# A change to a kernel

A Trainium2 kernel in raw Bass. Each change is traced through the code before it is run; then its result is given, and at the end why.

## The inputs

From the reference program:

~~~python
D_MODEL = 1024
BATCH = 1
SEQ = 256
DEPTH = 2
CHUNK = 64
N_MIXERS = 2
N_SB_LAYERS = (DEPTH + 1) // 2
N_RG_LAYERS = DEPTH // 2
SB_HEADS = 16
SB_HEAD_DIM = D_MODEL // SB_HEADS
Q_BLOCK = 128
RG_WIDTH = D_MODEL
RG_BLOCKS = 16
RG_BLOCK_DIM = RG_WIDTH // RG_BLOCKS
RG_CONV = 4
RG_C = 8.0
D_FF = 4 * D_MODEL
EPS = 1e-6
DEPTH_2 = 1
N_META = 16
CONV_CH = 512
CONV_KERNEL = 31
RWKV_WIDTH = 512
RWKV_HEAD = 64
RWKV_HEADS = RWKV_WIDTH // RWKV_HEAD
RANK_W = 64
RANK_A = 64
RANK_G = 128
N_BRANCH = 2
SHIFT_TOTAL = 3 * RWKV_WIDTH + RANK_W + RANK_A + RANK_G
IN_SPLITS = [CONV_CH, 2 * CONV_CH, 2 * CONV_CH + SHIFT_TOTAL]
IN_TOTAL = 2 * CONV_CH + SHIFT_TOTAL + N_BRANCH * D_MODEL
RWKV_SPLITS = [RWKV_WIDTH, 2 * RWKV_WIDTH, 3 * RWKV_WIDTH, 3 * RWKV_WIDTH + RANK_W, 3 * RWKV_WIDTH + RANK_W + RANK_A]
PEER_HEADS = 8
PEER_NKEYS = 128
PEER_EXPERTS = PEER_NKEYS * PEER_NKEYS
PEER_DHALF = 128
PEER_TOPK = 16
TOK_BLOCK = 256
RMS_EPS = 1e-6
LN_EPS = 1e-5
GN_EPS = 64e-5
def setup_inputs(seed=0):
    out = dict(first_inputs(seed))
    for name, value in second_inputs(seed + 1).items():
        if name != "x":
            out[name + "_2"] = value
    return out
def setup_inputs(seed=0):
    import zlib
    import numpy as np
    out = dict(_drawn_inputs(seed))
    spreads = {}
    factors = {'rg_conv_b': 2.675,
     'rg_b_a': 53.542,
     'rg_b_x': 25.585,
     'g_mix_2': 3.629,
     'conv_b_2': 28.884,
     'conv_ln_g_2': 40.568,
     'conv_ln_b_2': 43.136,
     'w_up_2': 6.665,
     'k_k_2': 18.789,
     'k_a_2': 3.194,
     'gn_g_2': 49.368,
     'gn_b_2': 47.184,
     'g_ffn_2': 25.792,
     'g_final_2': 31.603}
    for name, (base, spread) in spreads.items():
        noise = np.random.default_rng([zlib.crc32(name.encode()), seed]).standard_normal(out[name].shape)
        drawn = base * np.exp(spread * noise) if base else spread * noise
        out[name] = __import__('jax').numpy.asarray(drawn.astype(out[name].dtype))
    for name, factor in factors.items():
        out[name] = (out[name] * factor).astype(out[name].dtype)
    return out
~~~

## The kernel

This version passes the check below. Parts that the changes do not touch are left out, as marked.

~~~python
import math
import concourse.bass as bass
from concourse import mybir
from contextlib import ExitStack
F32 = mybir.dt.float32
F32R = mybir.dt.float32r
U32 = mybir.dt.uint32
ALU = mybir.AluOpType
ACT = mybir.ActivationFunctionType
AX = mybir.AxisListType
P = 128
D = 1024
KT = D // P
SEQ = 256
META = 16
TOK = META + SEQ
# ... lines 17 to 20 left out
CK = 31
RW = 512
RT = RW // P
RH = RW // HD
CH = 64
NCH = 5
WT = NCH * CH
PADC = CH - META
# ... lines 29 to 32 left out
SEL = PH * TOPK
# ... lines 34 to 39 left out
GR = 16
# ... lines 41 to 47 left out
    def add(self, name, bank=None):
        b = self.n % BANKS if bank is None else bank
        self.n += 1
        self.at[name] = (self.n, b, self.uses[b])
        self.uses[b] += 1
# ... lines 53 to 57 left out
def make_plan():
    plan = Plan()
    for kt in range(KT):
        plan.add(f"xT{kt}")
    plan.add("par")
# ... lines 63 to 68 left out
        for tt in range(2):
# ... lines 70 to 87 left out
        plan.loop(f"up{layer}", 4, range(BANKS))
        plan.loop(f"down{layer}", 4, (0, 1), more=6)
    plan.add("ms4")
    plan.add("ms5")
# ... lines 92 to 101 stand in the diff
    for m in range(RT):
# ... lines 103 to 108 stand in the diff
        for s in range(3):
            plan.add(f"nat{s}_{tt}")
    for tt in range(3):
        for s in range(5 if tt else 3):
            for par in range(2):
                plan.add(f"mat{s}_{par}_{tt}")
    for lv in range(1, LEVELS):
        for tt in range(3):
            plan.add(f"Y{lv}_{tt}")
        for tt in range(3):
            if lv < LEVELS - 1:
                plan.add(f"XY{lv}_{tt}")
            plan.add(f"YX{lv}_{tt}")
    for tt in range(3):
# ... lines 123 to 129 left out
        if c:
            plan.add(f"OA_{c}")
            plan.add(f"OB_{c}")
    for m in range(RT):
# ... lines 134 to 143 stand in the diff
        plan.add(f"ya{m}")
    for m in range(KT):
        plan.add(f"wo2{m}")
    plan.add("ms6")
# ... lines 148 to 154 left out
    for tt in range(2):
# ... lines 156 to 164 left out
for _name, _count in (("qkv", 12), ("wo", 4), ("up0", 16), ("down0", 16), ("rg_in", 8), ("rg_o", 4),
                      ("up1", 16), ("down1", 16), ("w_rwkv", 7), ("w_conv", 4), ("w_gate", 8),
# ... lines 167 to 182 left out
def make_used_at(plan):
# ... lines 184 to 192 left out
    of("w_conv", *[f"{n}{m}" for n in ("val", "cg") for m in range(RT)])
    of("w_gate", *[f"gl{m}" for m in range(2 * KT)])
# ... lines 195 to 208 left out
def build(nc, x, norm_mix, norm_mlp, mlp_w1, mlp_w2, sb_w_qkv, sb_w_o, rg_w_in, rg_conv_w,
# ... lines 210 to 214 left out
    with ctx:
# ... lines 216 to 219 left out
        plan = make_plan()
# ... lines 221 to 224 left out
        xT = sb("xT", [P, KT, TOK])
        sq = sb("sq", [P, KT, TOK])
        hT = sq
        h_hl = [sb(f"h_{part}", [P, KT, TOK], F32R) for part in ("high", "low")]
        rs = sb("rs", [P, WT])
        rtmp = sb("rtmp", [P, WT])
        par = sb("par", [P, 320])
# ... lines 232 to 245 left out
        reset = sb("reset", [P, WT])
# ... lines 247 to 270 left out
        arena = sb("arena", [P, ARENA])
        def area(at, *shape):
            size = math.prod(shape)
            assert at + size <= ARENA, (at, shape)
            flat = arena[:, at:at + size]
            if len(shape) == 1:
                return flat
            if len(shape) == 2:
                return flat.rearrange("p (a b) -> p a b", b=shape[1])
            return flat.rearrange("p (a b c) -> p a b c", b=shape[1], c=shape[2])
# ... lines 281 to 289 left out
        rS, iS, aS, tS, mS = (area(14360 + 2048 * j, KT, SEQ) for j in range(5))
        bd = area(24600, 2, KT, P)
        U, gg, bonus = area(0, RT, CK - 1 + TOK), area(1208, RT, SEQ), area(2232, RT, SEQ)
        zf = area(3256, ZT, WT)
# ... lines 294 to 302 stand in the diff
        G1, G2, G3 = area(26406, 3, RH, CH), area(19512, 2, RH, CH), area(20536, 2, RH, CH)
        owk, Yc, Uc, ST = area(16440, RT, SEQ), area(17464, RH, CH), area(17976, RH, CH), area(18488, 2, RT, CH)
        cy = area(5816, RT, SEQ)
        GAB = area(21798, 2 * KT, SEQ)
        mix, mt2, ct = area(17464, KT, SEQ), area(19512, SEQ), area(19768, RT, SEQ)
# ... lines 308 to 337 left out
        consts_built, pool_chain, act_chain, dve_chain = map(sem, (
            "consts_built", "pool_chain", "act_chain", "dve_chain"))
# ... lines 340 to 353 left out
        zf_ready, kks_ready, lw_ready, kkn_ready, ksq_ready, lp_ready, p_ready, rk_ready, kb_ready = map(sem, (
            "zf_ready", "kks_ready", "lw_ready", "kkn_ready", "ksq_ready", "lp_ready", "p_ready",
# ... lines 356 to 358 left out
        cy_ready, csq_ready, cin_ready, cin_sig, yb_in, mix_ready = map(sem, (
            "cy_ready", "csq_ready", "cin_ready", "cin_sig", "yb_in", "mix_ready"))
# ... lines 361 to 367 left out
        def norm_cols(j):
            return slice(0, TOK) if j == 5 else slice(META, TOK)
        real = slice(META, TOK)
        block = ctx.enter_context(nc.Block())
        def wait_group(eng, name):
            n, b, _ = plan.at[name]
            eng.wait_ge(group_done, n)
            return bank[b]
        def free(name):
            return bank_free[plan.at[name][1]]
        def wait_out(eng, *names):
            for name in names:
                _, b, used = plan.at[name]
                eng.wait_ge(bank_free[b], used + 1)
# ... lines 382 to 392 left out
        def _(sp_):
            def load(s, src, kt, cols):
# ... lines 395 to 398 left out
                sp_.dma_start(dst, src).then_inc(w_loaded[s % RING], 16)
# ... lines 400 to 443 left out
        def _(pool):
            chain = [0]
            def link(ins):
                chain[0] += 1
                ins.then_inc(pool_chain, 1)
                pool.wait_ge(pool_chain, chain[0])
# ... lines 450 to 467 left out
            def split_low(first, count):
                for n in range(first, first + count):
                    pool.wait_ge(w_high, n + 1)
                    g.tensor_tensor(unit(n, 1), raw_unit(n), unit(n, 0).bitcast(F32),
                                    ALU.subtract).then_inc(w_split, 1)
            def split_low_mlp(layer):
                n0 = UNIT[f"up{layer}"]
                with pool.Fori(0, MLP_UNITS // 8, 1) as i:
                    for j in range(8):
                        pool.wait_ge(w_high, i * 8 + (n0 + j + 1))
                        g.tensor_tensor(unit(n0 + j, 1), raw_unit(n0 + j), unit(n0 + j, 0).bitcast(F32),
                                        ALU.subtract).then_inc(w_split, 1)
# ... lines 480 to 533 left out
            for tt in range(2):
                for which, table in ((0, expert_u), (1, expert_v)):
                    first = (2 * tt + which) * (SEL // GR)
# ... lines 537 to 540 left out
                    with pool.Fori(0, SEL // GR // 2, 1) as i:
                        for half in range(2):
# ... lines 543 to 547 left out
                            pool.wait_ge(eix_copied, i * 2 + (first + half + 1))
# ... lines 549 to 556 left out
        def _(act):
            chain = [0]
            a = nc.scalar
            def link(ins):
                chain[0] += 1
                ins.then_inc(act_chain, 1)
                act.wait_ge(act_chain, chain[0])
            act.dma_start(xnat, x[0].rearrange("(t p) n -> p t n", p=P)).then_inc(x_loaded, 16)
            act.dma_start(metanat[0:META, :], meta_tokens).then_inc(x_loaded, 16)
# ... lines 566 to 580 left out
            def split_high(count=1):
                for n in range(split[0], split[0] + count):
                    s = UNITS_OF[n][0]
                    act.wait_ge(w_loaded[s % RING], 16 * (s // RING + 1))
                    if n >= UNITS and n not in (range(UNIT["w_gate"], UNIT["w_gate"] + UNITS)):
                        act.wait_ge(group_done, used_at[n - UNITS])
                    a.activation(unit(n, 0), raw_unit(n), ACT.Copy).then_inc(w_high, 1)
                split[0] += count
            def split_mlp(layer):
                n0 = UNIT[f"up{layer}"]
                with act.Fori(0, MLP_UNITS // 8 - 1, 1) as i:
                    for n in range(n0 + UNITS, n0 + UNITS + 8):
# ... lines 593 to 595 left out
                        a.activation(unit(n0 + n % 8, 0), raw_unit(n), ACT.Copy).then_inc(w_high, 1)
                split[0] += MLP_UNITS - 8
                split_high(UNITS)
            def norm(j, whole=0, units=False, after=0):
                c = norm_cols(j)
                def high(kt):
                    act.wait_ge(h_whole, KT * H_AT[j] + kt + 1)
                    a.activation(h_hl[0][:, kt, c], xg[:, kt, :] if whole == 1 else hT[:, kt, c],
                                 ACT.Copy).then_inc(h_high, 1)
                for kt in range(KT):
                    if units:
                        split_high()
# ... lines 608 to 611 left out
                split_high(after)
# ... lines 613 to 618 left out
            split_high(UNITS)
            norm(0, whole=2)
            for m in range(KT):
                pb = wait_group(act, f"q{m}")
                split_high()
                a.activation(qT[:, m, :], pb[:, 0:SEQ], ACT.Copy, scale=HD ** -0.5).then_inc(free(f"q{m}"), 1)
            split_high(UNIT["wo"] - KT)
            a.preload_act_table_set("natural_log_exp_and_others")
            for i in range(HEADS + 1):
                if i < HEADS:
# ... lines 629 to 633 left out
                    link(a.activation(t, t, ACT.Exp, scale=-1.0))
                    a.activation(t, t, ACT.Ln, bias=1.0).then_inc(lnz_ready, 1)
                if i >= 1:
# ... lines 637 to 643 left out
                    a.activation(wexp[:, h % 2, :], bank[plan.at[f"z{h}"][1]][:, 0:384],
                                 ACT.Exp).then_inc(free(f"z{h}"), 1)
            norm(1, whole=1, units=True)
            split_mlp(0)
            wait_out(act, "par")
            lam = par[:, 12 * KT:13 * KT]
            link(a.activation(lamc[:, 0, :], lam, ACT.Abs))
            link(a.activation(lamc[:, 1, :], lamc[:, 0, :], ACT.Exp, scale=-1.0))
# ... lines 652 to 654 left out
            for m in range(KT):
                pb = wait_group(act, f"rg{m}")
                split_high()
                a.activation(xraw[:, m, CONV - 1:], pb[:, 0:SEQ], ACT.Copy).then_inc(free(f"rg{m}"), 1)
            for m in range(KT):
                pb = wait_group(act, f"rg{KT + m}")
                split_high()
                a.activation(gate[:, m, :], pb[:, 0:SEQ], ACT.Gelu_apprx_tanh).then_inc(free(f"rg{KT + m}"), 1)
            for m in range(KT):
                pb = wait_group(act, f"ri{m}")
                a.activation(rS[:, m, :], pb[:, 0:SEQ], ACT.Sigmoid,
                             bias=par[:, 10 * KT + m:10 * KT + m + 1]).then_inc(ri_ready, 1)
                a.activation(iS[:, m, :], pb[:, SEQ:2 * SEQ], ACT.Sigmoid,
                             bias=par[:, 11 * KT + m:11 * KT + m + 1]).then_inc(free(f"ri{m}"), 1)
            act.wait_ge(ri_ready, KT)
            act.wait_ge(lam_ready, 2)
            for m in range(KT):
                a.activation(aS[:, m, :], rS[:, m, :], ACT.Exp, scale=lamc[:, 4, m:m + 1]).then_inc(at_ready, 1)
                a.activation(tS[:, m, :], rS[:, m, :], ACT.Tanh, scale=lamc[:, 3, m:m + 1]).then_inc(at_ready, 1)
            act.wait_ge(m_ready, 1)
            a.activation(mS, mS, ACT.Sqrt).then_inc(mroot_ready, 1)
            for m in range(2):
                act.wait_ge(y_ready, m + 1)
                h4 = slice(4 * m, 4 * m + 4)
                a.activation(m_hl[0][:, h4, :], gate[:, h4, :], ACT.Copy).then_inc(gate_high, 1)
            norm(3, whole=1, units=True)
            split_mlp(1)
            norm(4, after=UNITS)
            norm(5, whole=2)
            act.wait_ge(zf_ready, 1)
            for m in range(ZT):
# ... lines 686 to 698 stand in the diff
            for m in range(RT):
                pb = wait_group(act, f"wp{m}")
                a.activation(ld[:, m, :], pb[:, 0:WT], ACT.Sigmoid,
                             bias=par[:, 268 + m:269 + m]).then_inc(free(f"wp{m}"), 1)
            for m in range(RT):
# ... lines 704 to 716 stand in the diff
                    pb = wait_group(act, f"nat{s_}_{tt}")
                    a.activation(nat[s_][0:n, tt, :], pb[0:n, :], ACT.Copy,
                                 scale=-1.0 if s_ == 2 else 1.0).then_inc(free(f"nat{s_}_{tt}"), 1)
            for lv in range(1, LEVELS):
                for tt in range(3):
                    n = CH if tt == 0 else P
                    pb = wait_group(act, f"Y{lv}_{tt}")
                    a.activation(Y[0:n, tt].rearrange("p h s -> p (h s)"), pb[0:n, :],
                                 ACT.Copy).then_inc(free(f"Y{lv}_{tt}"), 1)
            for tt in range(3):
                n = CH if tt == 0 else P
                pb = wait_group(act, f"GV_{tt}")
                a.activation(G1[0:n, tt].rearrange("p h s -> p (h s)"), pb[0:n, :], ACT.Copy).then_inc(free(f"GV_{tt}"), 1)
            for c in range(NCH):
                p0 = CH * ((c - 1) % 2) if c else 0
                pb = wait_group(act, f"U_{c}")
                a.activation(Uc[p0:p0 + CH].rearrange("p h v -> p (h v)"), pb[p0:p0 + CH, :], ACT.Copy).then_inc(free(f"U_{c}"), 1)
                if c:
                    pb = wait_group(act, f"OA_{c}")
                    a.activation(owk[:, :, (c - 1) * CH:c * CH],
                                      pb[:, 0:RT * CH].rearrange("p (q t) -> p q t", t=CH), ACT.Copy).then_inc(free(f"OA_{c}"), 1)
            act.wait_ge(owk_ready, 1)
# ... lines 739 to 756 stand in the diff
                    split_high()
                act.wait_ge(mix_ready, m + 1)
                a.activation(h_hl[0][:, m, real], mix[:, m, :], ACT.Copy).then_inc(mix_high, 1)
            norm(6, whole=2, units=True)
            for m in range(2 * PH):
                pb = wait_group(act, f"pq{m}")
                if m < 2 * PH - UNITS:
                    split_high()
                a.activation(pq[:, m, :], pb[:, 0:SEQ], ACT.Copy).then_inc(free(f"pq{m}"), 1)
            for tt in range(2):
                for dst, nm in ((fnat, "xn"), (hnat, "hn")):
                    for m in range(2):
                        pb = wait_group(act, f"{nm}{tt}_{m}")
                        a.activation(dst[:, tt, 512 * m:512 * (m + 1)], pb[:, :], ACT.Copy).then_inc(free(f"{nm}{tt}_{m}"), 1)
            for tt in range(2):
                for m in range(4):
                    act.wait_ge(gsel_ready, 4 * tt + m + 1)
                    g3 = gsel[:, tt, 2 * TOPK * m:2 * TOPK * (m + 1)]
                    a.activation(g3, g3, ACT.Exp).then_inc(gsel_exp, 1)
# ... lines 776 to 785 left out
        def _(dve):
            chain = [0]
            v = nc.vector
            def link(ins):
                chain[0] += 1
                ins.then_inc(dve_chain, 1)
                dve.wait_ge(dve_chain, chain[0])
            def mark(ins):
                chain[0] += 1
                ins.then_inc(dve_chain, 1)
            def settle():
                dve.wait_ge(dve_chain, chain[0])
            def pc(i, m):
                return par[:, i * KT + m:i * KT + m + 1]
            def pr(i, m):
                return par[:, 256 + RT * i + m:257 + RT * i + m]
            def norm(j, gain=None, dst=hT):
# ... lines 803 to 812 left out
                for kt in range(KT):
                    ins = v.scalar_tensor_tensor(dst[:, kt, c], xT[:, kt, c], pc(gain, kt), rs[:, 0:n],
# ... lines 815 to 818 left out
            def low(j, whole):
                for kt in range(KT):
                    dve.wait_ge(h_high, KT * H_AT[j] + kt + 1)
                    v.tensor_tensor(h_hl[1][:, kt, norm_cols(j)], whole[:, kt, :],
                                    h_hl[0][:, kt, norm_cols(j)].bitcast(F32), ALU.subtract).then_inc(h_ready, 1)
# ... lines 824 to 834 left out
            for kt in range(KT):
                pb = wait_group(dve, f"xT{kt}")
                link(v.tensor_copy(xT[:, kt, :], pb[:, 0:TOK]))
                dve.sem_inc(free(f"xT{kt}"), 1)
                dve.sem_inc(x_ready, 1)
            pb = wait_group(dve, "par")
            mark(v.tensor_copy(par[:, 0:15 * KT], pb[:, 0:15 * KT]))
# ... lines 842 to 844 left out
            dve.sem_inc(free("par"), 1)
# ... lines 846 to 854 left out
            for i in range(HEADS + 3):
# ... lines 856 to 867 left out
                if i >= 3 and i % 2 == 1:
# ... lines 869 to 872 left out
                    v.tensor_tensor(low_, pb[:, 0:SEQ], high.bitcast(F32), ALU.subtract).then_inc(free(f"o{q}"), 1)
            residual([f"wo{m}" for m in range(KT)], mlp_norm=1)
            def mlp(layer):
                n0, banks, used = plan.at[f"up{layer}"]
                with dve.Fori(0, 4, 1) as i:
                    for j in range(BANKS):
# ... lines 879 to 881 left out
                        t, u_ = utmp[:, j % 2, :], utmp[:, 2 + j % 2, :]
# ... lines 883 to 887 left out
                        v.tensor_tensor(u_, t, t, ALU.mult).then_inc(u_step, 1)
                        step(1)
                        v.tensor_copy(high, u_).then_inc(u_step, 1)
                        step(2)
                        v.tensor_tensor(low, u_, high.bitcast(F32), ALU.subtract).then_inc(u_step, 1)
# ... lines 893 to 903 left out
            link(v.tensor_scalar(lamc[:, 3, :], par[:, 12 * KT:13 * KT], -1.0, 0.0, ALU.mult, ALU.max))
# ... lines 905 to 927 left out
            for m in range(KT):
                mark(v.tensor_tensor_scan(rS[:, m, :], aS[:, m, :], iS[:, m, :], 0.0, ALU.mult, ALU.add))
            settle()
# ... lines 931 to 934 left out
            for m in range(2):
                h4 = slice(4 * m, 4 * m + 4)
                dve.wait_ge(gate_high, m + 1)
                v.tensor_tensor(m_hl[1][:, h4], gate[:, h4], m_hl[0][:, h4].bitcast(F32),
                                ALU.subtract).then_inc(y_split, 1)
# ... lines 940 to 944 left out
            chain[0] += 1
            mark(v.memset(U[:, :, 0:CK - 1], 0.0))
            mark(v.memset(zr[:, :, 0:1], 0.0))
            settle()
            dve.sem_inc(zf_ready, 1)
            norm(5, 13)
            for m in range(ZT):
                wait_out(dve, f"zr{m}")
                z = zf[:, m, PADC:]
                link(v.tensor_tensor(z, zr[:, m, 0:TOK], zr[:, m, 1:], ALU.subtract))
                mark(v.scalar_tensor_tensor(z, z, par[:, 296 + m:297 + m], zr[:, m, 1:], ALU.mult, ALU.add))
            settle()
            dve.sem_inc(zf_ready, 1)
            for m in range(RT):
                mark(v.tensor_scalar(kk[:, m, :], kZ[:, m, :], pr(5, m), None, ALU.mult))
# ... lines 960 to 967 stand in the diff
            wait_out(dve, *[f"kks{m}" for m in range(RT)])
            link(v.reciprocal(Bh, Bh))
            dve.sem_inc(kkn_ready, 1)
            wait_out(dve, *[f"wp{m}" for m in range(RT)])
            link(v.tensor_scalar(ld, ld, DECAY, None, ALU.mult))
            dve.wait_ge(consts_built, 3)
            for m in range(RT):
                mark(v.tensor_tensor_scan(LP[:, m, :], reset[:], ld[:, m, :], 0.0, ALU.mult, ALU.add))
            settle()
            dve.sem_inc(lp_ready, 1)
            link(v.tensor_tensor(ld, LP, ld, ALU.subtract))
            dve.sem_inc(lp_ready, 1)
            dve.wait_ge(ksq_ready, 1)
            link(v.tensor_tensor(kk, kk, Kh, ALU.mult))
            wait_out(dve, *[f"ap{m}" for m in range(RT)])
            for m in range(RT):
                mark(v.tensor_scalar(Bh[:, m, :], aa[:, m, :], pr(6, m), omka[:, m:m + 1], ALU.mult, ALU.add))
            settle()
            link(v.tensor_tensor(kZ, kZ, Bh, ALU.mult))
            link(v.tensor_tensor(Kh, rZ, kZ, ALU.mult))
            for m in range(RT):
# ... lines 989 to 997 stand in the diff
            wait_out(dve, *[f"bon{m}" for m in range(RT)])
            dve.wait_ge(p_ready, 1)
            mark(v.tensor_tensor(aa, aa, kk, ALU.mult))
            mark(v.tensor_tensor(rZ, rZ, Pd, ALU.mult))
            mark(v.tensor_tensor(kZ, kZ, Pi, ALU.mult))
            settle()
            mark(v.tensor_tensor(aa, aa, Pi, ALU.mult))
            mark(v.tensor_tensor(kk, kk, ld, ALU.mult))
            ends = Pd.rearrange("p m (c j) -> p (m c) j", j=CH)[:, :, CH - 1:CH]
            mark(v.tensor_copy(pend[:].rearrange("p m c -> p (m c)").unsqueeze(2), ends))
            settle()
            def chunks(t):
                return t.rearrange("p m (c j) -> p (m c) j", j=CH)
            pend_b = pend[:].rearrange("p m c -> p (m c)").unsqueeze(2).broadcast_to([P, RT * NCH, CH])
            mark(v.tensor_tensor(chunks(Kh), chunks(kZ), pend_b, ALU.mult))
# ... lines 1013 to 1018 stand in the diff
                for s_ in range(5 if tt else 3):
                    dst, mask = ((NT[0:n, tt], strict), (Nm[0:n, tt], lower), (G1[0:n, tt], strict),
                                 (G2[0:n, max(tt - 1, 0)], incl), (G3[0:n, max(tt - 1, 0)], nincl))[s_]
                    dst = dst.rearrange("p (q two) t -> p two q t", two=2)
                    for par_ in range(2):
                        pb = wait_group(dve, f"mat{s_}_{par_}_{tt}")
                        v.tensor_tensor(dst[:, par_], pb[0:n, 0:256].rearrange("p (q t) -> p q t", t=CH),
# ... lines 1026 to 1031 stand in the diff
                                       lvl[0:n, which, :].unsqueeze(1).broadcast_to([n, RH, CH]), ALU.mult)
            for tt in range(3):
                n = CH if tt == 0 else P
                eye_b = eye[0:n].unsqueeze(1).broadcast_to([n, RH, CH])
                for dst, src, which in ((X, Nm, 0), (XT, NT, LEVELS)):
                    link(block_of(dst, src, which, tt))
                    link(v.tensor_tensor(dst[0:n, tt], eye_b, dst[0:n, tt], ALU.subtract))
                link(block_of(MT, NT, LEVELS + 1, tt))
                dve.sem_inc(mt_ready, 1)
            for lv in range(1, LEVELS):
                for tt in range(3):
                    n = CH if tt == 0 else P
                    if lv < LEVELS - 1:
                        pb = wait_group(dve, f"XY{lv}_{tt}")
                        xx = X[0:n, tt].rearrange("p h s -> p (h s)")
                        v.tensor_tensor(xx, xx, pb[0:n, :], ALU.subtract).then_inc(free(f"XY{lv}_{tt}"), 1)
                    pb = wait_group(dve, f"YX{lv}_{tt}")
                    xx = XT[0:n, tt].rearrange("p h s -> p (h s)")
                    v.tensor_tensor(xx, xx, pb[0:n, :], ALU.subtract).then_inc(free(f"YX{lv}_{tt}"), 1)
# ... lines 1051 to 1056 stand in the diff
                tt = (c + 1) // 2
                p0 = CH * ((c - 1) % 2) if c else 0
                rows_ = slice(p0, p0 + CH)
                if c == 0:
# ... lines 1061 to 1070 left out
                if c:
                    link(v.tensor_tensor(new, old, pend[:, :, c:c + 1].broadcast_to([P, RT, CH]), ALU.mult))
                pb = wait_group(dve, f"S_{c}")
                pv = pb[:, 0:RT * CH].rearrange("p (q t) -> p q t", t=CH)
                if c:
                    link(v.tensor_tensor(new, new, pv, ALU.add))
                else:
# ... lines 1078 to 1089 stand in the diff
                link(v.tensor_tensor(owk[:, m, :], owk[:, m, :], pb[:, 0:SEQ], ALU.subtract))
                dve.sem_inc(free(f"gm{m}"), 1)
            link(v.tensor_tensor(osq, owk, owk, ALU.mult))
            dve.sem_inc(osq_ready, 1)
            for m in range(RT):
                pb = wait_group(dve, f"gv{m}")
                link(v.tensor_scalar(orr[:, m, :], pb[:, 0:SEQ], GN_EPS, None, ALU.add))
# ... lines 1097 to 1119 stand in the diff
                part = slice(RT * i, RT * (i + 1))
# ... lines 1121 to 1132 stand in the diff
            dve.sem_inc(free("lv"), 1)
            dve.sem_inc(csq_ready, 1)
            dve.wait_ge(rs_ready, RS_AT["ln"])
            link(v.tensor_tensor(cy, cy, rs[:, 0:SEQ].unsqueeze(1).broadcast_to([P, RT, SEQ]), ALU.mult))
            for m in range(RT):
                mark(v.tensor_scalar(cy[:, m, :], cy[:, m, :], pr(1, m), pr(2, m), ALU.mult, ALU.add))
            settle()
            dve.sem_inc(cin_ready, 1)
            dve.wait_ge(cin_sig, 1)
            link(v.tensor_tensor(cy, cy, ct, ALU.mult))
            dve.sem_inc(cin_sig, 1)
            split_branch(1)
            wait_out(dve, *[f"gl{m}" for m in range(2 * KT)][KT:])
            for m in range(KT):
                pb = wait_group(dve, f"yb{m}")
                v.tensor_tensor(mix[:, m, :], pb[:, 0:SEQ], GAB[:, KT + m, :], ALU.mult).then_inc(free(f"yb{m}"), 1)
            for m in range(KT):
                pb = wait_group(dve, f"ya{m}")
                link(v.tensor_tensor(mt2, pb[:, 0:SEQ], GAB[:, m, :], ALU.mult))
# ... lines 1152 to 1154 left out
            for m in range(KT):
                dve.wait_ge(mix_high, m + 1)
                v.tensor_tensor(h_hl[1][:, m, real], mix[:, m, :], h_hl[0][:, m, real].bitcast(F32),
                                ALU.subtract).then_inc(mix_split, 1)
# ... lines 1159 to 1164 left out
            def top16(vals, idx, src, rest):
                for r_ in range(src.shape[1]):
                    mark(v.max(vals[:, r_, 0:8], src[:, r_, :]))
                settle()
                for r_ in range(src.shape[1]):
                    mark(v.max_index(idx[:, r_, 0:8], vals[:, r_, 0:8], src[:, r_, :]))
                    mark(v.match_replace(rest[:, r_, :], vals[:, r_, 0:8], src[:, r_, :], NEG))
                settle()
                for r_ in range(src.shape[1]):
                    mark(v.max(vals[:, r_, 8:16], rest[:, r_, :]))
                settle()
                for r_ in range(src.shape[1]):
                    mark(v.max_index(idx[:, r_, 8:16], vals[:, r_, 8:16], rest[:, r_, :]))
                settle()
            def choose(tt, m):
# ... lines 1180 to 1184 left out
                mark(v.tensor_copy(topf[:, hc], topi[:, hc]))
                for h in (2 * m, 2 * m + 1):
                    mark(v.tensor_tensor(cand[:, h, :].rearrange("p (i j) -> p i j", j=TOPK),
                                         topv[:, 2 * h, :].unsqueeze(2).broadcast_to([P, TOPK, TOPK]),
                                         topv[:, 2 * h + 1, :].unsqueeze(1).broadcast_to([P, TOPK, TOPK]), ALU.add))
                settle()
                top16(bv[:, hs], bi[:, hs], cand[:, hs], cand2[:, hs])
                g3 = gsel[:, tt, :].rearrange("p (h s) -> p h s", s=TOPK)[:, hs]
                link(v.tensor_tensor(g3, bv[:, hs], bv[:, hs, 0:1].broadcast_to([P, 2, TOPK]), ALU.subtract))
                dve.sem_inc(gsel_ready, 1)
                mark(v.tensor_scalar(bt[:, hs], bi[:, hs], 4, None, ALU.logical_shift_right))
                mark(v.tensor_scalar(bt2[:, hs], bi[:, hs], TOPK - 1, None, ALU.bitwise_and))
                settle()
                mark(v.tensor_copy(rowf[:, hs], bt[:, hs]))
                mark(v.tensor_copy(colf[:, hs], bt2[:, hs]))
                settle()
                n = 2 * TOPK
                for src, half, dst in ((rowf, 0, i1f), (colf, 1, i2f)):
                    o_ = oh[:, n * m:n * (m + 1), :]
                    link(v.tensor_tensor(o_, src[:, hs].rearrange("p h s -> p (h s)").unsqueeze(2).broadcast_to([P, n, TOPK]),
                                         io16[:].unsqueeze(1).broadcast_to([P, n, TOPK]), ALU.is_equal))
                    for h in range(2):
                        oo = o_[:, TOPK * h:TOPK * (h + 1), :]
                        mark(v.tensor_tensor(oo, oo, topf[:, 4 * m + 2 * h + half, :].unsqueeze(1).broadcast_to(
                            [P, TOPK, TOPK]), ALU.mult))
                    settle()
# ... lines 1211 to 1225 left out
            def dot_rounds(tt, r0, count):
                first = 2 * tt * (SEL // GR) + r0
                with dve.Fori(0, count, 1) as i:
                    for j in range(GR):
                        dve.wait_ge(row_loaded[j], i * 16 + 16 * (first + 1))
# ... lines 1231 to 1233 left out
                        dve.wait_ge(rows_free, i * GR + (GR * (first + 1) + j + 1))
                    v.tensor_copy(dots[:, tt, bass.ds(i * GR + r0 * GR, GR)], dot16).then_inc(dot_saved, 1)
                    dve.wait_ge(dot_saved, i + (SEL // GR * tt + r0 + 1))
            for tt in range(2):
# ... lines 1238 to 1252 left out
                first = (2 * tt + 1) * (SEL // GR)
                with dve.Fori(0, SEL // GR, 1) as i:
                    v.tensor_copy(coef16, coef[:, tt, bass.ds(i * GR, GR)]).then_inc(coef_copied, 1)
                    dve.wait_ge(coef_copied, i + (SEL // GR * tt + 1))
                    for j in range(GR):
                        dve.wait_ge(row_loaded[j], i * 16 + 16 * (first + 1))
                        v.scalar_tensor_tensor(yacc, grow(j), coef16[:, j:j + 1], yacc, ALU.mult,
                                               ALU.add).then_inc(rows_free, 1)
                        dve.wait_ge(rows_free, i * GR + (GR * (first + 1) + j + 1))
# ... lines 1262 to 1271 left out
        def _(pe):
# ... lines 1273 to 1312 left out
            def project(names, phase, moving, ready=None, first=0):
                for g_, name in enumerate(names):
                    per = 2 if UNITS_OF[UNIT[phase]][2] == "wide" else 1
                    if g_ % per == 0:
                        w = split_unit(UNIT[phase] + first + g_ // per)
                    pb = open_bank(name)
                    kts = w[0].shape[1]
                    for kt in range(kts):
                        if g_ == 0 and ready is not None:
                            pe.wait_ge(*ready(kt))
                        r = moving(kt)
                        last = products(pb[:, 0:r[0].shape[-1]],
                                        [t[:, kt, (g_ % per) * P:(g_ % per + 1) * P] for t in w], r,
                                        kt == 0, kt == kts - 1)
                    last.then_inc(group_done, 1)
            def h_real(kt):
                return [h[:, kt, real] for h in h_hl]
            def h_all(kt):
# ... lines 1331 to 1336 left out
            project([f"q{m}" for m in range(KT)], "qkv", h_real, ready=h_wait(0))
            project([f"k{m}" for m in range(KT)], "qkv", h_real, first=KT)
            for j in range(4):
                banks = [open_bank(f"v{j}_{tt}") for tt in range(2)]
                for half in range(2):
                    w = split_unit(UNIT["qkv"] + 2 * KT + 2 * j + half)
                    for tt in range(2):
                        for k in range(4):
                            kt = 4 * half + k
                            last = products(banks[tt][:, 0:256],
                                            [h[:, kt, META + tt * P:META + (tt + 1) * P] for h in h_hl],
# ... lines 1348 to 1352 left out
            for i in range(HEADS + 2):
# ... lines 1354 to 1359 left out
                if 1 <= i <= HEADS:
                    pe.wait_ge(sp_ready, i)
                    pb = bank[plan.at[f"z{i - 1}"][1]]
                    s_ = sp[:, (i - 1) % 2, :]
                    mm(pb[:, 0:256], neg_tri[:], s_[:, 0:256], start=False, stop=True, skip_group_check=True)
                    mm(pb[:, P:256], neg_one[:], s_[:, 256:384], start=False, stop=True, skip_group_check=True)
                    mm(pb[:, 256:384], neg_tri[:], s_[:, 256:384], start=False, stop=True,
# ... lines 1367 to 1380 left out
            project([f"wo{m}" for m in range(KT)], "wo", m_all)
            def mlp(layer):
# ... lines 1383 to 1385 left out
                def mlp_products(dst, n, moving, kt, first, last_):
                    return products(dst, [unit(split0 + n, part)[:, kt, :] for part in range(2)],
                                    [t[:, kt, :] for t in moving], first, last_)
# ... lines 1389 to 1399 left out
                with pe.Fori(0, 4, 1) as i:
                    for j in range(2):
                        pe.wait_ge(bank_free[banks[j]], i + used[j])
                    for q in range(4):
                        for j in range(2):
                            pe.wait_ge(w_split, i * 8 + (split0 + MLP_UNITS // 2 + 2 * q + j + 1))
                            u_q = [u_[:, q * KT:(q + 1) * KT, :] for u_ in u_hl]
# ... lines 1407 to 1412 left out
            project([f"rg{m}" for m in range(2 * KT)], "rg_in", h_real, ready=h_wait(2))
# ... lines 1414 to 1417 left out
                mm(pb[:, 0:SEQ], bd[:, 0, m, :], xc[:, m, :], start=True, stop=True)
                mm(pb[:, SEQ:2 * SEQ], bd[:, 1, m, :], xc[:, m, :], start=True, stop=True).then_inc(group_done, 1)
            project([f"rgo{m}" for m in range(KT)], "rg_o", m_all, ready=lambda kt: (y_split, kt // 4 + 1))
            mlp(1)
# ... lines 1422 to 1428 stand in the diff
            pe.wait_ge(consts_built, 3)
            pe.wait_ge(kks_ready, 1)
            for m in range(RT):
                one(f"kks{m}", head_sum[:], Kh[:, m, :])
            pe.wait_ge(updown_loaded, 48)
            pe.wait_ge(lw_ready, 2)
            for m in range(RT):
                one(f"wp{m}", updown[0:64, m * P:(m + 1) * P], tlw[0:64])
            for m in range(RT):
# ... lines 1438 to 1443 stand in the diff
            pe.wait_ge(kb_ready, 1)
            for tt in range(3):
                n = CH if tt == 0 else P
                c0 = 0 if tt == 0 else CH + (tt - 1) * P
                for s_, src in enumerate((vZ, Kh, Bh)):
                    pb = open_bank(f"nat{s_}_{tt}")
                    for m in range(RT):
                        last = transposed(pb[0:n, m * P:(m + 1) * P], src[:, m, c0:c0 + n], P)
# ... lines 1452 to 1456 left out
            for tt in range(3):
                for s_, (left, right) in enumerate(((aa, kk), (kk, aa), (kZ, kk), (kZ, rZ), (aa, rZ))[:5 if tt else 3]):
                    for par_ in range(2):
                        pb = open_bank(f"mat{s_}_{par_}_{tt}")
# ... lines 1461 to 1474 left out
            for lv in range(1, LEVELS):
                for tt in range(3):
                    pe.wait_ge(mt_ready, 3 * (lv - 1) + tt + 1)
                    per_chunk(f"Y{lv}_{tt}", MT, X, tt)
                for tt in range(3):
                    wait_out(pe, f"Y{lv}_{tt}")
                    if lv < LEVELS - 1:
                        per_chunk(f"XY{lv}_{tt}", XT, Y, tt)
                    per_chunk(f"YX{lv}_{tt}", Y, XT, tt)
# ... lines 1484 to 1526 left out
                    last.then_inc(group_done, 1)
            pe.wait_ge(owk_ready, 1)
            for m in range(RT):
                one(f"gm{m}", head_mean[:], owk[:, m, :])
# ... lines 1531 to 1545 stand in the diff
            project([f"ya{m}" for m in range(KT)], "conv_out", lambda kt: [y[:, RT + kt, :] for y in y_hl])
            project([f"wo2{m}" for m in range(KT)], "wo2", h_real, ready=lambda kt: (mix_split, kt + 1))
            norm(6)
            w = slot(SLOTS["keys"], NK)
# ... lines 1550 to 1562 left out
            for m in range(5):
                if m < 4:
                    project([f"pq{j}" for j in range(4 * m, 4 * m + 4)], "w_q", h_real,
                            ready=h_wait(6) if m == 0 else None, first=4 * m)
                if m:
                    scores(0, m - 1)
            for tt in range(2):
                for m in range(4 if tt else 0):
                    scores(1, m)
                for name, src in (("xn", hT), ("hn", xT)):
                    for m in range(2):
                        pb = open_bank(f"{name}{tt}_{m}")
                        for j in range(4):
                            last = transposed(pb[:, j * P:(j + 1) * P],
                                              src[:, 4 * m + j, META + tt * P:META + (tt + 1) * P], P)
# ... lines 1578 to 1600 left out
~~~

## The check

Each version is built for the chip and then run in the instruction-level simulator with its race detector on. The run must end, and the outputs must be finite and agree with the reference within bounds. A version can fail by a data race, a semaphore race, a deadlock, NaN or inf, wrong values, a read of memory that it has not written, or a refusal by the build. The simulator fills memory that was never written with NaN and refuses most reads of bytes that still belong to an earlier tile.

## Change 1, to the kernel above

~~~diff
--- before.py
+++ after.py
@@ -92,10 +92,6 @@
     for m in range(ZT):
         plan.add(f"zr{m}")
     for m in range(RT):
-        plan.add(f"val{m}")
-    for m in range(RT):
-        plan.add(f"cg{m}")
-    for m in range(RT):
         plan.add(f"kks{m}")
     for m in range(RT):
         plan.add(f"wp{m}")
@@ -103,6 +99,10 @@
         plan.add(f"ap{m}")
     for m in range(RT):
         plan.add(f"gp{m}")
+    for m in range(RT):
+        plan.add(f"val{m}")
+    for m in range(RT):
+        plan.add(f"cg{m}")
     for m in range(RT):
         plan.add(f"bon{m}")
     for tt in range(3):
@@ -134,10 +134,12 @@
         plan.add(f"gm{m}")
     for m in range(RT):
         plan.add(f"gv{m}")
-    for m in range(2 * KT):
+    plan.add("lm")
+    for m in range(KT):
         plan.add(f"gl{m}")
-    plan.add("lm")
     plan.add("lv")
+    for m in range(KT, 2 * KT):
+        plan.add(f"gl{m}")
     for m in range(KT):
         plan.add(f"yb{m}")
     for m in range(KT):
@@ -294,9 +296,9 @@
         rZ, kZ, vZ = zf[:, 0:RT, :], zf[:, RT:2 * RT, :], zf[:, 2 * RT:3 * RT, :]
         kk, aa = area(7736, RT, WT), area(9016, RT, WT)
         zr = area(10296, ZT, TOK + 1)
-        Kh, Bh = area(14118, RT, WT), area(15398, RT, WT)
-        tlw, slg = area(16678, WT), area(16998, SEQ)
-        ld, LP, Pd, Pi = (area(17254 + 1280 * j, RT, WT) for j in range(4))
+        ld, LP, Pd, Kh, Bh = (area(10296 + 1280 * j, RT, WT) for j in range(5))
+        Pi = LP
+        tlw, slg = area(16696, WT), area(17016, SEQ)
         val, cg = area(25766, RT, TOK), area(26854, RT, TOK)
         Nm, NT, X, XT, Y, MT = (area(10296 + 1536 * j, 3, RH, CH) for j in range(6))
         nat = [area(21798 + 1536 * j, 3, RW) for j in range(3)]
@@ -686,13 +688,6 @@
                 pb = wait_group(act, f"zr{m}")
                 split_high()
                 a.activation(zr[:, m, 1:], pb[:, 0:TOK], ACT.Copy).then_inc(free(f"zr{m}"), 1)
-            for m in range(RT):
-                pb = wait_group(act, f"val{m}")
-                split_high()
-                a.activation(val[:, m, :], pb[:, 0:TOK], ACT.Copy).then_inc(free(f"val{m}"), 1)
-            for m in range(RT):
-                pb = wait_group(act, f"cg{m}")
-                a.activation(cg[:, m, :], pb[:, 0:TOK], ACT.Sigmoid).then_inc(free(f"cg{m}"), 1)
             act.wait_ge(zf_ready, 2)
             a.activation(tlw[0:64], zf[0:64, 12, :], ACT.Tanh).then_inc(lw_ready, 1)
             a.activation(slg, zf[:, 13, CH:WT], ACT.Sigmoid).then_inc(lw_ready, 1)
@@ -704,13 +699,24 @@
                 pb = wait_group(act, f"ap{m}")
                 a.activation(aa[:, m, :], pb[:, 0:WT], ACT.Sigmoid,
                              bias=par[:, 272 + m:273 + m]).then_inc(free(f"ap{m}"), 1)
+            for m in range(RT):
+                pb = wait_group(act, f"gp{m}")
+                a.activation(gg[:, m, :], pb[:, 0:SEQ], ACT.Copy).then_inc(free(f"gp{m}"), 1)
             act.wait_ge(kkn_ready, 1)
             a.activation(Kh, Bh, ACT.Sqrt).then_inc(ksq_ready, 1)
             act.wait_ge(lp_ready, 1)
             link(a.activation(Pd, LP, ACT.Exp))
-            link(a.activation(Pi, LP, ACT.Exp, scale=-1.0))
+            a.activation(Pi, LP, ACT.Exp, scale=-1.0).then_inc(act_chain, 1)
+            chain[0] += 1
             act.wait_ge(lp_ready, 2)
             a.activation(ld, ld, ACT.Exp).then_inc(p_ready, 1)
+            for m in range(RT):
+                pb = wait_group(act, f"val{m}")
+                split_high()
+                a.activation(val[:, m, :], pb[:, 0:TOK], ACT.Copy).then_inc(free(f"val{m}"), 1)
+            for m in range(RT):
+                pb = wait_group(act, f"cg{m}")
+                a.activation(cg[:, m, :], pb[:, 0:TOK], ACT.Sigmoid).then_inc(free(f"cg{m}"), 1)
             for tt in range(3):
                 n = CH if tt == 0 else P
                 for s_ in range(3):
@@ -739,18 +745,22 @@
             split_high(UNITS)
             act.wait_ge(osq_ready, 2)
             a.activation(orr, orr, ACT.Sqrt).then_inc(rs_ready, 1)
-            for m in range(2 * KT):
-                pb = wait_group(act, f"gl{m}")
-                split_high()
-                a.activation(GAB[:, m, :], pb[:, 0:SEQ], ACT.Sigmoid).then_inc(free(f"gl{m}"), 1)
+            def gates(first, count):
+                for m in range(first, first + count):
+                    pb = wait_group(act, f"gl{m}")
+                    split_high()
+                    a.activation(GAB[:, m, :], pb[:, 0:SEQ], ACT.Sigmoid).then_inc(free(f"gl{m}"), 1)
+            gates(0, KT)
             act.wait_ge(yb_in, 1)
             a.activation(y_hl[0][:, 0:RT, :], owk, ACT.Copy).then_inc(y_high, 1)
             act.wait_ge(csq_ready, 2)
             a.activation(rs[:, 0:SEQ], rtmp[:, 0:SEQ], ACT.Sqrt).then_inc(rs_ready, 1)
+            gates(KT, KT // 2)
             act.wait_ge(cin_ready, 1)
             a.activation(ct, cy, ACT.Sigmoid).then_inc(cin_sig, 1)
             act.wait_ge(cin_sig, 2)
             a.activation(y_hl[0][:, RT:2 * RT, :], cy, ACT.Copy).then_inc(y_high, 1)
+            gates(KT + KT // 2, KT // 2)
             split_high(UNITS)
             for m in range(KT):
                 if m % 2:
@@ -960,8 +970,6 @@
             settle()
             v.tensor_tensor(Kh, kk, kk, ALU.mult).then_inc(kks_ready, 1)
             link(v.tensor_scalar(omka[:], par[:, 280:284], -1.0, 1.0, ALU.mult, ALU.add))
-            wait_out(dve, *[f"val{m}" for m in range(RT)], *[f"cg{m}" for m in range(RT)])
-            link(v.tensor_tensor(U[:, :, CK - 1:], val, cg, ALU.mult))
             for m in range(RT):
                 pb = wait_group(dve, f"kks{m}")
                 v.tensor_scalar(Bh[:, m, :], pb[:, 0:WT], 1e-24, None, ALU.max).then_inc(free(f"kks{m}"), 1)
@@ -989,9 +997,6 @@
                 mark(v.tensor_scalar(Kh[:, m, :], Kh[:, m, :], pr(7, m), None, ALU.mult))
             settle()
             dve.sem_inc(rk_ready, 1)
-            for m in range(RT):
-                pb = wait_group(dve, f"gp{m}")
-                v.tensor_copy(gg[:, m, :], pb[:, 0:SEQ]).then_inc(free(f"gp{m}"), 1)
             for m in range(RT):
                 pb = wait_group(dve, f"bon{m}")
                 v.tensor_tensor(bonus[:, m, :], vZ[:, m, CH:WT], pb[:, 0:SEQ], ALU.mult).then_inc(free(f"bon{m}"), 1)
@@ -1013,6 +1018,23 @@
             mark(v.tensor_tensor(chunks(Bh), chunks(aa), pend_b, ALU.mult))
             settle()
             dve.sem_inc(kb_ready, 1)
+            wait_out(dve, *[f"val{m}" for m in range(RT)], *[f"cg{m}" for m in range(RT)])
+            link(v.tensor_tensor(U[:, :, CK - 1:], val, cg, ALU.mult))
+            tap = [0]
+            def taps(count):
+                for t in range(tap[0], min(tap[0] + count, CK)):
+                    settle()
+                    for m in range(RT):
+                        u_ = U[:, m, META + t:META + t + SEQ]
+                        w_ = par[:, 128 + RT * t + m:129 + RT * t + m]
+                        if t == 0:
+                            mark(v.tensor_scalar(cy[:, m, :], u_, w_, pr(0, m), ALU.mult, ALU.add))
+                        else:
+                            mark(v.scalar_tensor_tensor(cy[:, m, :], u_, w_, cy[:, m, :], ALU.mult, ALU.add))
+                    if t == CK - 1:
+                        settle()
+                        dve.sem_inc(cy_ready, 1)
+                tap[0] += count
             wait_out(dve, *[f"nat{s_}_{tt}" for tt in range(3) for s_ in range(3)])
             for tt in range(3):
                 n = CH if tt == 0 else P
@@ -1026,6 +1048,7 @@
                                         mask[0:n].unsqueeze(1).broadcast_to([n, 4, CH]),
                                         ALU.mult).then_inc(free(f"mat{s_}_{par_}_{tt}"), 1)
                 wait_out(dve, *[f"mat{s_}_{par_}_{tt}" for s_ in range(2) for par_ in range(2)])
+                taps(1)
             def block_of(dst, src, which, tt):
                 n = CH if tt == 0 else P
                 return v.tensor_tensor(dst[0:n, tt], src[0:n, tt],
@@ -1051,6 +1074,7 @@
                     if lv < LEVELS - 1:
                         link(block_of(MT, NT, LEVELS + lv + 1, tt))
                         dve.sem_inc(mt_ready, 1)
+                    taps(2 if tt == 2 else 1)
             dve.wait_ge(group_done, plan.at["GV_2"][0])
             wait_out(dve, *[f"GV_{tt}" for tt in range(3)])
             for c in range(NCH):
@@ -1078,12 +1102,14 @@
                     link(v.tensor_copy(new, pv))
                 dve.sem_inc(free(f"S_{c}"), 1)
                 dve.sem_inc(st_ready, 1)
+                taps(1)
                 if c:
                     pb = wait_group(dve, f"OB_{c}")
                     wait_out(dve, f"OA_{c}")
                     ov = owk[:, :, (c - 1) * CH:c * CH]
                     link(v.tensor_tensor(ov, ov, pb[:, 0:RT * CH].rearrange("p (q t) -> p q t", t=CH), ALU.add))
                     dve.sem_inc(free(f"OB_{c}"), 1)
+                    taps(1)
             dve.sem_inc(owk_ready, 1)
             for m in range(RT):
                 pb = wait_group(dve, f"gm{m}")
@@ -1097,23 +1123,19 @@
                 dve.sem_inc(free(f"gv{m}"), 1)
             link(v.reciprocal(orr, orr))
             dve.sem_inc(osq_ready, 1)
-            for t in range(CK):
-                settle()
-                for m in range(RT):
-                    u_ = U[:, m, META + t:META + t + SEQ]
-                    w_ = par[:, 128 + RT * t + m:129 + RT * t + m]
-                    if t == 0:
-                        mark(v.tensor_scalar(cy[:, m, :], u_, w_, pr(0, m), ALU.mult, ALU.add))
-                    else:
-                        mark(v.scalar_tensor_tensor(cy[:, m, :], u_, w_, cy[:, m, :], ALU.mult, ALU.add))
-            settle()
-            dve.sem_inc(cy_ready, 1)
+            taps(CK)
+            pb = wait_group(dve, "lm")
+            link(v.tensor_tensor(cy, cy, pb[:, 0:SEQ].unsqueeze(1).broadcast_to([P, RT, SEQ]), ALU.subtract))
+            dve.sem_inc(free("lm"), 1)
+            link(v.tensor_tensor(ct, cy, cy, ALU.mult))
+            dve.sem_inc(csq_ready, 1)
             dve.wait_ge(rs_ready, RS_AT["gn"])
             link(v.tensor_tensor(owk, owk, orr, ALU.mult))
             for m in range(RT):
                 mark(v.tensor_scalar(owk[:, m, :], owk[:, m, :], pr(8, m), pr(9, m), ALU.mult, ALU.add))
             settle()
             link(v.tensor_tensor(owk, owk, bonus, ALU.add))
+            wait_out(dve, *[f"gp{m}" for m in range(RT)])
             link(v.tensor_tensor(owk, owk, gg, ALU.mult))
             dve.sem_inc(yb_in, 1)
             def split_branch(i):
@@ -1121,12 +1143,7 @@
                 dve.wait_ge(y_high, i + 1)
                 v.tensor_tensor(y_hl[1][:, part, :], (owk, cy)[i], y_hl[0][:, part, :].bitcast(F32),
                                 ALU.subtract).then_inc(y_split, 1)
-            pb = wait_group(dve, "lm")
             split_branch(0)
-            link(v.tensor_tensor(cy, cy, pb[:, 0:SEQ].unsqueeze(1).broadcast_to([P, RT, SEQ]), ALU.subtract))
-            dve.sem_inc(free("lm"), 1)
-            link(v.tensor_tensor(ct, cy, cy, ALU.mult))
-            dve.sem_inc(csq_ready, 1)
             pb = wait_group(dve, "lv")
             link(v.tensor_scalar(rtmp[:, 0:SEQ], pb[:, 0:SEQ], LN_EPS, None, ALU.add))
             link(v.reciprocal(rtmp[:, 0:SEQ], rtmp[:, 0:SEQ]))
@@ -1422,7 +1439,6 @@
             norm(4)
             norm(5)
             project([f"zr{m}" for m in range(ZT)], "w_rwkv", h_all, ready=h_wait(5))
-            project([f"{n}{m}" for n in ("val", "cg") for m in range(RT)], "w_conv", h_all)
             def one(name, lhsT, rhs):
                 pb = open_bank(name)
                 mm(pb[:, 0:rhs.shape[-1]], lhsT, rhs, start=True, stop=True).then_inc(group_done, 1)
@@ -1438,6 +1454,7 @@
                 one(f"ap{m}", updown[64:128, m * P:(m + 1) * P], zf[64:128, 12, :])
             for m in range(RT):
                 one(f"gp{m}", gup[:, m * P:(m + 1) * P], slg)
+            project([f"{n}{m}" for n in ("val", "cg") for m in range(RT)], "w_conv", h_all)
             pe.wait_ge(rk_ready, 1)
             for m in range(RT):
                 one(f"bon{m}", head_sum[:], Kh[:, m, CH:WT])
@@ -1531,15 +1548,14 @@
             pe.wait_ge(osq_ready, 1)
             for m in range(RT):
                 one(f"gv{m}", head_mean[:], osq[:, m, :])
-            project([f"gl{m}" for m in range(2 * KT)], "w_gate", h_real)
-            pe.wait_ge(cy_ready, 1)
-            for name, src, s_, n in (("lm", cy, csq_ready, 1), ("lv", ct, csq_ready, 1)):
+            for name, src, ready in (("lm", cy, cy_ready), ("lv", ct, csq_ready)):
+                pe.wait_ge(ready, 1)
                 pb = open_bank(name)
-                if name == "lv":
-                    pe.wait_ge(csq_ready, 1)
                 for m in range(RT):
                     last = mm(pb[:, 0:SEQ], mean_c[:], src[:, m, :], start=m == 0, stop=m == RT - 1)
                 last.then_inc(group_done, 1)
+                first = 0 if name == "lm" else KT
+                project([f"gl{m}" for m in range(first, first + KT)], "w_gate", h_real, first=first)
             pe.wait_ge(y_split, 3)
             project([f"yb{m}" for m in range(KT)], "rwkv_out", lambda kt: [y[:, kt, :] for y in y_hl])
             pe.wait_ge(y_split, 4)
~~~

### Trace

1. The hunks in order.
   - Plan: `val*`/`cg*` move from before `kks*` to after `gp*`. `lm` goes before `gl0`, and `lv` goes between `gl7` and `gl8`.
   - Areas: `ld, LP, Pd, Kh, Bh` sit at 10296 + 1280j. `Pi = LP`. `tlw` is at 16696 and `slg` at 17016.
   - ACT: the `val`/`cg` copies move behind `p_ready`. `gg` is now copied by ACT. `Pi` is written without `link`, with `chain[0]` advanced by hand.
   - ACT gates: the sixteen gate copies are split 8, 4, 4 around `yb_in`, `csq_ready`, `cin_sig`.
   - DVE: the `U` product moves behind `kb_ready`. The `gp` copy is dropped. `taps` spreads the 31 convolution taps. The `lm` subtraction and `ct` square move ahead of the `owk` tail. `wait_out` on `gp*` is added.
   - PE: the `w_conv` projection goes after `gp`. `lm` and `lv` are interleaved with the two gate halves.

2. Areas, in fp32 columns.
   - `RT*WT` = 4·320 = 1280, and ZT = 1792/128 = 14.
   - `zf` = 3256..7736, `kk` 7736..9016, `aa` 9016..10296, `zr` 10296..14118 (14·273 = 3822).
   - New: `ld` 10296..11576, `LP` 11576..12856, `Pd` 12856..14136, `Kh` 14136..15416, `Bh` 15416..16696, `tlw` 16696..17016, `slg` 17016..17272.

3. Does the new `ld`/`LP`/`Pd` meet a live `zr`? ACT writes `ld` from `wp{m}` after `act.wait_ge(zf_ready, 2)`. DVE raises that count after `settle()` behind the last read of `zr`. `LP` and `Pd` come later still. `Kh` starts at 14136, above `zr`'s end at 14118. This closes.

4. `Pi = LP`: who still reads `LP` when ACT overwrites it? The DVE lines are:
   - `settle()`, `dve.sem_inc(lp_ready, 1)`
   - `link(v.tensor_tensor(ld, LP, ld, ALU.subtract))`
   - `dve.sem_inc(lp_ready, 1)`

   The ACT lines are:
   - `act.wait_ge(lp_ready, 1)`
   - `link(a.activation(Pd, LP, ACT.Exp))`
   - `a.activation(Pi, LP, ACT.Exp, scale=-1.0).then_inc(act_chain, 1)`
   - `act.wait_ge(lp_ready, 2)`

   At `lp_ready` = 1 both engines are released. DVE reads 11576..12856 for the subtraction. ACT first reads the same columns, then waits for its own `act_chain`, then writes those columns. The wait for value 2, which would prove the subtraction finished, stands after the write. `act_chain` says nothing about DVE.

5. Could another wait order that pair? Between the first `lp_ready` increment and the subtraction DVE has no wait, but the write needs the reverse order, DVE's read before ACT's write. The last DVE event ACT has seen is `lp_ready` = 1, issued before the subtraction. No printed line between it and the `Pi` write waits on DVE. In the old layout `Pi` was 17254 + 3·1280 = 21094, apart from `LP`, so value 1 sufficed. Now the overwrite is unordered. The Trainium skill's overview says engines run in parallel unless a semaphore stands between them. In time DVE has a whole ACT pass over 1280 elements to finish its subtraction, so the values may come out right; the order is still missing.

6. The self-read of `Pi` over `LP`: `Pd`'s exponential is linked before it, and the second exponential is elementwise in place. The hand-written `chain[0] += 1` keeps the count equal to the increments. `p_ready` rises at `ld`'s exponential, issued after the `Pi` write. The Trainium skill gives ScalarE a strict FIFO queue. The old code did wait for `Pi` to complete before `p_ready`; now `p_ready`'s increment, on the later exponential, shows DVE that `Pi` is complete before it reads it in `kZ*Pi`. This closes.

7. The moved `U` product. DVE: `dve.sem_inc(kb_ready, 1)`, then `wait_out(dve, val*, cg*)`, then `link(v.tensor_tensor(U[:, :, CK - 1:], val, cg, ALU.mult))`. Here `val` = 25766..26854 and `nat[2]` = 24870..26406, whose middle third (tt = 1) is 25382..25894. The overlaps with `val` are 25766..25894 for tt = 1 and 25894..26406 for tt = 2.

8. What holds ACT's `nat[2]` copies until `U` is done? PE starts the transposes at `pe.wait_ge(kb_ready, 1)`, raised before `U`. ACT waits only for `wait_group(act, f"nat{s_}_{tt}")`. Bank waits, with eight banks per core: the nine nat groups follow `cg0..3` and `bon0..3`, so nat0..3 reuse the `cg` banks, nat4..7 the `bon` banks, and nat8 reuses nat0's. `cg` is freed by ACT, and `bon` by DVE before `kb_ready`. None is freed by DVE after `U`. In the old order `U` preceded `kb_ready`, and that ordered it. This is a second certain missing order: DVE reading `val` against ACT writing `nat[2]` for tt = 1 and 2.

9. `cy` (5816..6840) now fills early over `vZ` (5816..7096). Readers of `vZ` are the `bonus` product on DVE, earlier, and the `nat0_*` transposes. The first `taps(1)` comes after `wait_out(dve, nat…)`, so PE has finished with `vZ`. The mats read `kZ`, `rZ`, `aa`, `kk`, all outside `cy`. This closes.

10. Taps count: 3 in the mat loop. Each level gives 1 + 1 + 2, and the chunk loop gives 5 + 4. That asks for 3 + 20 + 9 = 32, so all 31 taps are done by the end of the chunk loop, and `min(…, CK)` leaves `taps(CK)` none. Each tap starts with `settle()`, and `cy_ready` is raised once at t = 30. PE waits for it before `lm`. This closes.

11. Do the `X`, `XT`, `Y` blocks (10296 onwards, to 17976) meet `Kh`, `Bh`, `Pd`? DVE writes `Nm`/`NT` only after `wait_out` on all nat groups, which ends PE's reads of `Kh` and `Bh`. DVE's own reads of `ld` and `Pi` were settled before `kb_ready`. PE's read of `slg` ended with `gp*`, which precedes nat on PE. This closes.

12. `gg` by ACT: the reader waits with `wait_out(dve, gp*)` before `owk*gg`. PSUM read by ScalarE into SBUF is legal. This closes.

13. Gate order for a hang: PE runs lm, gl0..7, lv, gl8..15, as the plan does. DVE raises `csq_ready` from `lm` without waiting on ACT gates. ACT's first eight gates need only PE groups that precede `lv`. `gates(KT, KT // 2)` waits on gl8..11, after `lv`, whose operand `ct` is already made. `cin_ready` on DVE does not need gates 12..15. No cycle appears in the printed lines.

14. Weighing. Step 4 is met first: ACT overwrites `LP` through `Pi` having seen only `lp_ready` = 1, while DVE's `LP - ld` has no order before it, on every schedule. Step 8 follows: `nat[2]` against the `U` read of `val`. No deadlock or range fault was found ahead of these. The race detector should stop the run on one of the two unordered pairs, most likely the `Pi`/`LP` pair.

Verdict before the run: it fails with a data race (chance of passing: 3 in 100).

### Result

The version failed with a data race.

~~~text
RaceCondition: Single-core race (core 0)
WRITE(arena) without proper synchronization with prior op READ(arena) which is DVE instruction #581, but this WRITE is only synchronized with DVE instructions through #580.
Prior Instruction I-4512 : DVE TensorTensor out=[dt.float32@arena_set+10296:[[27942, 128], [1, 1280]]] in=[dt.float32@arena_set+11576:[[27942, 128], [1, 1280]], dt.float32@arena_set+10296:[[27942, 128], [1, 1280]]] op=AluOpType.subtract  update:S[dve_chain]++1
Current Instruction I-2871 : ACT Activation wait:S[act_chain]>=35 out=[dt.float32@arena_set+11576:[[27942, 128], [1, 1280]]] in=[dt.float32@arena_set+11576:[[27942, 128], [1, 1280]], 0, -1, 0] func=ActivationFunctionType.Exp  update:S[act_chain]++1
~~~

## Trying a fix

Step 4 holds: I-4512 is DVE #581, `LP - ld`, reading 11576; I-2871 is ACT writing `Pi` there, waiting only for `act_chain` 35. The write needs `lp_ready` 2. Step 8's pair needs `U` before `kb_ready`.

~~~diff
--- before.py
+++ after.py
@@ -707,7 +707,6 @@
             act.wait_ge(lp_ready, 1)
             link(a.activation(Pd, LP, ACT.Exp))
-            a.activation(Pi, LP, ACT.Exp, scale=-1.0).then_inc(act_chain, 1)
-            chain[0] += 1
             act.wait_ge(lp_ready, 2)
+            link(a.activation(Pi, LP, ACT.Exp, scale=-1.0))
             a.activation(ld, ld, ACT.Exp).then_inc(p_ready, 1)
             for m in range(RT):
@@ -1018,7 +1017,7 @@
             mark(v.tensor_tensor(chunks(Bh), chunks(aa), pend_b, ALU.mult))
             settle()
-            dve.sem_inc(kb_ready, 1)
             wait_out(dve, *[f"val{m}" for m in range(RT)], *[f"cg{m}" for m in range(RT)])
             link(v.tensor_tensor(U[:, :, CK - 1:], val, cg, ALU.mult))
+            dve.sem_inc(kb_ready, 1)
             tap = [0]
             def taps(count):
~~~

Value 2 of `lp_ready` follows the linked subtraction, so the in-place exponential is ordered, and `link` keeps `act_chain` exact. `kb_ready` after `U` orders `nat[2]` behind the reads of `val`. PE projects `val` and `cg` before it waits for `kb_ready`, so no cycle arises. What remains is the left-out part: the areas of `osq` and `orr` against the earlier `ct` write, and the weight-unit order around the moved `w_conv`. Chance of passing: 77 in 100.

The patched version passed the check.

The run bears out the first fault; step 8's opening was not tested alone, and the patched version was not run on a chip. The wait for `lp_ready` 2 before the write cures it. "waiting only for `act_chain` 35": ACT had also passed `lp_ready` 1. "needs `U` before `kb_ready`": a wait before ACT's later `nat[2]` copies suffices. The hunk gives up overlap of transposes with `U`.

## Why change 1 failed

The deciding rule is the Trainium skill's overview: engines run in parallel and only semaphores order them, so the hazard on a chip is real. In the original kernel the wait for 1 sufficed, because `Pi` lay apart from `LP`.

Whether values would change on a chip is open (not run).

The trace in hindsight. The forecast before the first run was right. Step 4 decided it, and step 5 excluded another ordering wait.

Step 4 is false in "At `lp_ready` = 1 both engines are released": DVE has no wait on `lp_ready`; only ACT is released.

Step 11 is false in "`X`, `XT`, `Y` blocks (10296 onwards, to 17976)": `X` starts at 13368; `Nm` starts at 10296, and the six blocks run through `MT` to 19512. Its conclusion is unharmed.

Step 8's bank reuse takes eight banks, while the line setting `BANKS` is left out. The failing run settles the `Pi`/`LP` pair alone. The patched version lacks step 8's opening, because DVE raises `kb_ready` after `U` and PE waits for it before the `nat` transposes. Step 8's opening was not reported by a run.

To carry over. When a change makes one buffer an alias of another, check that the new writer is ordered after every other engine's last read of the old buffer, not just after the write that made its data ready. When it moves a read past a ready signal, check the writers that reuse those bytes.
